# A change to a kernel

A Trainium2 kernel in Tile for eight cores. Each change is traced through the code before it is run; then its result is given, and at the end why.

## The inputs

From the reference program:

~~~python
D_MODEL = 2048
BATCH = 1
SEQ = 256
DEPTH = 1
HEAD_DIM = 64
ATTN_WIDTH = D_MODEL // 2
N_Q_HEADS = ATTN_WIDTH // HEAD_DIM
N_KV_HEADS = N_Q_HEADS // 4
GQA_GROUP = N_Q_HEADS // N_KV_HEADS
N_BRANCH = 3
CMP_LEN = 32
CMP_STRIDE = 16
CMP_OVERLAP = CMP_LEN // CMP_STRIDE
SLC_LEN = 64
SLC_TOPK = 16
WINDOW = 512
Q_BLOCK = 64
CONV_CHANNELS = D_MODEL - ATTN_WIDTH
CONV_TAPS = 31
D_MIX = ATTN_WIDTH + CONV_CHANNELS
D_FF = ((8 * D_MODEL // 3 + 255) // 256) * 256
FFN_CONV_TAPS = 3
N_BUCKETS = 32
MAX_DISTANCE = 128
NORM_EPS = 1e-6
NEG_INF = -1e30
Q_COLS = ATTN_WIDTH
KV_COLS = N_BRANCH * 2 * N_KV_HEADS * HEAD_DIM
GATE_COLS = N_BRANCH * N_Q_HEADS
CONV_IN_COLS = 2 * CONV_CHANNELS
IN_COLS = Q_COLS + KV_COLS + GATE_COLS + CONV_IN_COLS
kernel_name = "hymba_nsa_conformer_convffn"
_drawn_inputs = setup_float32
def setup_float32(seed: int = 0) -> dict:
    key = jax.random.key(0)
    ks = jax.random.split(key, 18)
    f32 = jnp.float32
    nrm = lambda k, shape, s: jax.random.normal(k, shape, f32) * s
    return {
        "x": nrm(ks[0], (BATCH, SEQ, D_MODEL), 1.0),
        "rel_bias": nrm(ks[1], (N_BUCKETS, N_Q_HEADS), 0.5),
        "mix_norm_g": 1.0 + nrm(ks[2], (DEPTH, D_MODEL), 0.02),
        "w_in": nrm(ks[3], (DEPTH, D_MODEL, IN_COLS), D_MODEL ** -0.5),
        "cmp_pos": nrm(ks[4], (DEPTH, 2, CMP_LEN, HEAD_DIM), 0.1),
        "cmp_w1": nrm(ks[5], (DEPTH, 2, CMP_LEN * HEAD_DIM, HEAD_DIM), (CMP_LEN * HEAD_DIM) ** -0.5),
        "cmp_w2": nrm(ks[6], (DEPTH, 2, HEAD_DIM, HEAD_DIM), HEAD_DIM ** -0.5),
        "conv_w": nrm(ks[7], (DEPTH, CONV_TAPS, CONV_CHANNELS), CONV_TAPS ** -0.5),
        "conv_b": nrm(ks[8], (DEPTH, CONV_CHANNELS), 0.01),
        "conv_ln_g": 1.0 + nrm(ks[9], (DEPTH, CONV_CHANNELS), 0.02),
        "conv_ln_b": nrm(ks[10], (DEPTH, CONV_CHANNELS), 0.01),
        "w_out": nrm(ks[11], (DEPTH, D_MIX, D_MODEL), D_MIX ** -0.5),
        "ffn_norm_g": 1.0 + nrm(ks[12], (DEPTH, D_MODEL), 0.02),
        "w_up": nrm(ks[13], (DEPTH, D_MODEL, 2 * D_FF), D_MODEL ** -0.5),
        "ffn_conv_w": nrm(ks[14], (DEPTH, FFN_CONV_TAPS, 2 * D_FF), FFN_CONV_TAPS ** -0.5),
        "ffn_conv_b": nrm(ks[15], (DEPTH, 2 * D_FF), 0.01),
        "w_down": nrm(ks[16], (DEPTH, D_FF, D_MODEL), D_FF ** -0.5),
        "final_norm_g": 1.0 + nrm(ks[17], (D_MODEL,), 0.02),
    }
def setup_float32(seed=0):
    import zlib
    import numpy as np
    out = dict(_drawn_inputs(seed))
    spreads = {}
    factors = {'mix_norm_g': 5.15,
     'conv_b': 19.758,
     'conv_ln_g': 18.777,
     'conv_ln_b': 38.337,
     'ffn_norm_g': 4.195,
     'ffn_conv_b': 21.42,
     'final_norm_g': 22.551,
     'cmp_pos': 3.05}
    for name, (base, spread) in spreads.items():
        noise = np.random.default_rng([zlib.crc32(name.encode()), seed]).standard_normal(out[name].shape)
        drawn = base * np.exp(spread * noise) if base else spread * noise
        out[name] = __import__('jax').numpy.asarray(drawn.astype(out[name].dtype))
    for name, factor in factors.items():
        out[name] = (out[name] * factor).astype(out[name].dtype)
    return out
def setup_inputs():
    return {k: jnp.asarray(v).astype(jnp.bfloat16) for k, v in setup_float32(0).items()}
~~~

## The kernel

This version passes the check below. Parts that the changes do not touch are left out, as marked.

~~~python
import math
import ml_dtypes
import numpy as np
import concourse.bass as bass
import concourse.tile as tile
from concourse import mybir
BF = mybir.dt.bfloat16
F32 = mybir.dt.float32
ALU = mybir.AluOpType
ACT = mybir.ActivationFunctionType
AX = mybir.AxisListType
GROUPS = [list(range(8))]
EPS = 1e-6
NEG = -1e30
D = 2048
KT = 16
QC = 128
KVC = 192
FFH = 704
NB = 32
def input_shard_spec():
    ax = ("core_a", "core_b", "hbm")
    return {
        "rel_bias": (None, ax),
        "conv_w": (None, None, ax),
        "conv_b": (None, ax),
        "conv_ln_g": (None, ax),
        "conv_ln_b": (None, ax),
        "w_down": (None, ax, None),
    }
def _buckets(dist):
    n = np.maximum(dist, 0)
    nf = np.maximum(n, 1).astype(np.float32)
    half = NB // 2
    ratio = np.log(nf / np.float32(half)).astype(np.float32) / np.float32(math.log(128 / half))
    large = np.minimum(half + (ratio * np.float32(NB - half)).astype(np.int32), NB - 1)
    return np.where(n < half, n, large)
def _const_bf16():
    c = np.zeros((128, 640), np.float32)
    c[:, 0:128] = np.eye(128)
    c[:, 128:256] = np.eye(128)[::-1]
    dist = 255 - np.arange(384)
    buck = _buckets(dist)
    for m in range(384):
        if dist[m] >= 0:
            c[buck[m], 256 + m] = 1.0
        else:
            c[32, 256 + m] = 1.0
    return c.astype(ml_dtypes.bfloat16)
def _const_f32():
    c = np.zeros((128, 132), np.float32)
    grp = np.arange(128) // 8
    c[:, 0:128] = (grp[:, None] == grp[None, :]).astype(np.float32) / 2048.0
    c[:, 128] = (np.arange(128) >= 31).astype(np.float32)
    c[:, 129] = EPS * 256.0
    return c
def kernel(tc: tile.TileContext, ins: dict, outs: list) -> None:
    nc = tc.nc
    V, S, G, T, Y = nc.vector, nc.scalar, nc.gpsimd, nc.tensor, nc.sync
    cb_d = nc.inline_tensor(_const_bf16(), name="const_b")
    cf_d = nc.inline_tensor(_const_f32(), name="const_f")
    rscr = nc.dram_tensor("rscr", [2, 384], BF)
    x_d = ins["x"][0]
    win = ins["w_in"][0].rearrange("(k p) n -> p k n", p=128)
    wup_d = ins["w_up"][0].rearrange("(k p) n -> p k n", p=128)
    out_d = outs[0][0]
    E_ = mybir.EngineType
    ORDERED = {E_.PE, E_.DVE, E_.Activation, E_.Pool, E_.SP}
# ... lines 69 to 72 left out
    ):
        def st(name, shape, dt=BF, tag=None, bufs=1):
            if tag:
                return sb.tile(shape, dt, name=name, tag=tag, bufs=bufs)
            return sb.tile(shape, dt, name=name)
        def bank(shape, dt=F32, name="bank"):
            return pp.tile(shape, dt, name=name, tag="bank")
        def mm(out, lhsT, rhs, start, stop):
            return T.matmul(out, lhsT=lhsT, rhs=rhs, start=start, stop=stop, skip_group_check=True)
        def gate_on(load, inst):
            tc.add_manual_dep(load.ins, inst.ins.name,
                              mybir.DependencyInfo(mybir.DependencyClass.Sync, mybir.DependencyReason.DATA),
                              reason="leave the DMA engines to the exchange")
        ident = st("ident", [128, 128])
        anti_t = st("anti", [128, 128])
        onehot_t = st("onehot", [33, 384])
        cf = st("cf", [128, 132], F32)
        anti = anti_t[:]
        onehot = onehot_t[:]
        blk = cf[:, 0:128]
        valid0 = cf[:, 128:129]
        kvm = st("kvm", [128, 2, KVC])
        kva = st("kva", [128, 2, 8 * KVC])
        stm = st("stm", [128, 12], F32)
        sta = st("sta", [128, 8, 12], F32)
        r1 = [st(f"r1_{j}", [128, 8, 256]) for j in range(2)]
# ... lines 99 to 107 left out
        with coll as cc, tc.manual_schedule(engines=ORDERED):
            xt = [st(f"x_{t}", [128, D], tag="xo", bufs=2) for t in range(2)]
            Y.dma_start(out=xt[0][:], in_=x_d[0:128, :])
            Y.dma_start(out=ident[:], in_=cb_d[:, 0:128])
            gmr = st("gmr", [16, 128])
            Y.dma_start(out=gmr[:], in_=ins["mix_norm_g"][0].rearrange("(k p) -> k p", p=128))
            Y.dma_start(out=xt[1][:], in_=x_d[128:256, :])
            pid = Y.partition_id()
            gpid = G.partition_id()
            vpid = V.partition_id()
            wkv = st("wkv", [128, KT, KVC + 48])
            for i in range(4):
                Y.dma_start(out=wkv[:, 4 * i:4 * i + 4, 0:KVC],
                            in_=win[:, 4 * i:4 * i + 4, bass.ds(pid * KVC + 1024, KVC)])
            Y.dma_start(out=anti, in_=cb_d[:, 128:256])
            wcv = st("wcv", [128, KT, 256], tag="wA")
            wcv_loads = []
            for i in range(4):
                for hh in range(2):
                    wcv_loads.append(
                        Y.dma_start(out=wcv[:, 4 * i:4 * i + 4, 128 * hh:128 * hh + 128],
                                    in_=win[:, 4 * i:4 * i + 4, bass.ds(pid * 128 + (2608 + 1024 * hh), 128)]))
            wq = st("wq", [128, KT, QC])
            for i in range(4):
                Y.dma_start(out=wq[:, 4 * i:4 * i + 4, :],
                            in_=win[:, 4 * i:4 * i + 4, bass.ds(pid * QC, QC)])
            Y.dma_start(out=wkv[:, :, KVC:KVC + 48], in_=win[:, :, 2560:2608])
            w1 = st("w1", [128, 32, 128], tag="wB")
            w2k = st("w2k", [128, 128])
            w2v = st("w2v", [128, 64])
            relx = st("relx", [33, 2])
            ssx = st("ssx", [128, 2, 2], F32)
            mh = st("mh", [128, 2], F32)
            qz = st("qz", [128, 2, 256])
            hs = st("hs", [128, 384])
            pc = st("pc", [128, 2, 128])
            act = st("act", [128, 6, 256])
            up = st("up", [128, 30 + 256])
            sc = st("sc", [128, 2, 2, 15], F32)
            onef = st("onef", [128, 128], F32)
            ones = st("ones", [128, 128])
            warm = st("warm", [128, 1], F32)
            V.memset(warm[:], 0.0)
            S.activation(out=warm[:], in_=warm[:], func=ACT.Exp)
            V.memset(relx[32:33, :], NEG)
            V.memset(w2k[:], 0.0)
            V.memset(w2v[:], 0.0)
            V.memset(ssx[:], 0.0)
            V.memset(mh[:], -0.5)
            V.memset(w1[:], 0.0)
            V.memset(qz[:], 0.0)
            V.memset(hs[:], 0.0)
            V.memset(pc[:], 0.0)
# ... lines 161 to 165 left out
            for i in range(2):
                Y.dma_start(out=w1[64 * i:64 * i + 64, :, 64 * i:64 * i + 64],
                            in_=ins["cmp_w1"][0, i].rearrange("(l d) e -> d l e", d=64))
            Y.dma_start(out=cf[:], in_=cf_d[:, :])
            wo = st("wo", [128, 2, D])
            for i in (1, 0):
                Y.dma_start(out=wo[:, i, :], in_=ins["w_out"][0, bass.ds(pid * 128 + 1024 * i, 128), :])
            xres = st("xres", [128, 2, 256])
            for j in range(2):
                Y.dma_start(out=xres[:, j, :],
                            in_=x_d[bass.ds(pid * 16 + 128 * j, 16), :].rearrange("a (c f) -> (a c) f", c=8))
            gff = st("gff", [128, 256])
            Y.dma_start(out=gff[:], in_=ins["ffn_norm_g"][0].rearrange("(c f) -> c f", c=8)
                        .unsqueeze(0).to_broadcast([16, 8, 256]))
            wup = st("wup", [128, KT, 2 * FFH])
            wup_loads = []
            for k in range(KT):
                for hh in range(2):
                    wup_loads.append(
                        Y.dma_start(out=wup[:, k, hh * FFH:(hh + 1) * FFH],
                                    in_=wup_d[:, k, bass.ds(pid * FFH + 5632 * hh, FFH)]))
            gfi = st("gfi", [128, 256])
            Y.dma_start(out=gfi[:], in_=ins["final_norm_g"][:].rearrange("(c f) -> c f", c=8)
                        .unsqueeze(0).to_broadcast([16, 8, 256]))
            cvr = st("cvr", [34, 128])
            posr = st("posr", [32, 2, 64])
            G.dma_start(out=relx[0:32, :], in_=ins["rel_bias"][:, :])
            G.dma_start(out=onehot, in_=cb_d[0:33, 256:640])
            G.dma_start(out=posr[:], in_=ins["cmp_pos"][0].rearrange("t l d -> l t d"))
            G.dma_start(out=cvr[0:31, :], in_=ins["conv_w"][0])
            G.dma_start(out=cvr[31:32, :], in_=ins["conv_b"][:, :])
            G.dma_start(out=cvr[32:33, :], in_=ins["conv_ln_g"][:, :])
            G.dma_start(out=cvr[33:34, :], in_=ins["conv_ln_b"][:, :])
            fcr = st("fcr", [4, 2 * FFH])
            gmT = st("gmT", [128, 16], F32)
            rsx = st("rsx", [128, 2], F32)
            rsh = st("rsh", [128, 2], F32)
            xj = st("xj", [128, D], tag="xno", bufs=2)
            xj2 = st("xj2", [128, D], tag="xno", bufs=2)
            xT = st("xT", [128, KT, 256])
            H = D // 2
            b0 = bank([128, 128], BF)
            xb = [[bank([128, 4, 128], BF) for _ in range(4)], [bank([128, 8, 128], BF) for _ in range(2)]]
            def xslot(t, k):
                return xb[0][k // 4][:, k % 4, :] if t == 0 else xb[1][k % 2][:, k // 2, :]
            def xpose(t):
                for k in range(KT):
                    T.transpose(xslot(t, k), xt[t][:, k * 128:(k + 1) * 128], ident[:])
            def evac(t):
                for k in range(KT):
                    b = xslot(t, k)
                    o = xT[:, k, t * 128:(t + 1) * 128]
                    if (k >= 12 if t == 0 else k % 2 == 0):
                        S.activation(out=o, in_=b, func=ACT.Copy, scale=gmT[:, k:k + 1])
                    else:
                        V.tensor_scalar(out=o, in0=b, scalar1=gmT[:, k:k + 1], scalar2=None, op0=ALU.mult)
            S.activation(out=xj[:], in_=xt[0][:], func=ACT.Square, accum_out=ssx[:, 0, 0:1])
            T.transpose(b0[:, 0:16], gmr[:], ident[0:16, 0:16])
            V.tensor_copy(gmT[:], b0[:, 0:16])
            xpose(0)
            evac(0)
            xpose(1)
            evac(1)
            brr = bank([2, 384])
            mm(brr[:], relx[:], onehot, True, True)
            rrow = st("rrow", [2, 384])
            S.copy(out=rrow[:], in_=brr[:])
            G.dma_start(out=rscr[:, :], in_=rrow[:])
            S.activation(out=xj2[:, 0:H], in_=xt[1][:, 0:H], func=ACT.Square, accum_out=ssx[:, 1, 0:1])
            V.scalar_tensor_tensor(out=xj2[:, H:], in0=xt[1][:, H:], scalar=1.0, in1=xt[1][:, H:],
                                   op0=ALU.mult, op1=ALU.mult, accum_out=ssx[:, 1, 1:2])
            ssm = st("ssm", [128, 2], F32)
            V.tensor_tensor(out=ssm[:], in0=ssx[:, :, 0], in1=ssx[:, :, 1], op=ALU.add)
            V.tensor_scalar(out=ssm[:], in0=ssm[:], scalar1=1.0 / D, scalar2=EPS, op0=ALU.mult, op1=ALU.add)
            G.tensor_tensor(out=rsx[:], in0=ssm[:], in1=mh[:], op=ALU.pow)
            bkv = [bank([128, KVC]) for _ in range(2)]
            for k in range(KT):
                for t in range(2):
                    mm(bkv[t][:], xT[:, k, t * 128:(t + 1) * 128], wkv[:, k, 0:KVC], k == 0, k == KT - 1)
            S.activation(out=kvm[:, 0, :], in_=bkv[0][:], func=ACT.Copy, scale=rsx[:, 0:1])
            last = V.tensor_scalar(out=kvm[:, 1, :], in0=bkv[1][:], scalar1=rsx[:, 1:2], scalar2=None, op0=ALU.mult)
            for ld in wcv_loads[4:]:
                gate_on(ld, last)
            inc = cc.remote_dma_broadcast_einops(
                kva[:].rearrange("p t (r f) -> p t r f", r=8), kvm[:], remote_sem=cc.sems[0],
                repeat="R p t f -> S p t R f")
            cc.wait_inc(cc.sems[0], inc, acquire=[kva[:]])
            rr = st("rr", [128, 2, 256])
            rap = rscr[:, :]
            G.dma_start(out=rr[:], in_=bass.AP(rap.tensor, 0, [[1, 128], [384, 2], [1, 256]]))
            G.tensor_scalar(out=rsh[:], in0=rsx[:], scalar1=0.5, scalar2=None, op0=ALU.mult)
            b1 = bank([128, 256], BF)
            T.transpose(b1[:, 0:34], cvr[:], ident[0:34, 0:34])
            cvT = st("cvT", [128, 34], F32)
            V.tensor_copy(cvT[:], b1[:, 0:34])
            G.dma_start(out=w2k[0:64, 0:64], in_=ins["cmp_w2"][0, 0])
            G.dma_start(out=w2k[0:64, 64:128], in_=ins["cmp_w2"][0, 0])
            G.dma_start(out=w2v[64:128, :], in_=ins["cmp_w2"][0, 1])
            for hh in range(2):
                G.dma_start(out=fcr[0:3, hh * FFH:(hh + 1) * FFH],
                            in_=ins["ffn_conv_w"][0, :, bass.ds(gpid * FFH + 5632 * hh, FFH)])
                G.dma_start(out=fcr[3:4, hh * FFH:(hh + 1) * FFH],
                            in_=ins["ffn_conv_b"][:, bass.ds(gpid * FFH + 5632 * hh, FFH)])
            dgr = st("dgr", [128, 2, 128], F32)
            brb = bank([128, 256])
            for t in range(2):
                V.tensor_scalar(out=dgr[:, t, :], in0=ident[:], scalar1=rsx[:, t:t + 1], scalar2=None, op0=ALU.mult)
                mm(brb[:, t * 128:(t + 1) * 128], onef[:], dgr[:, t, :], t == 0, True)
            rb = st("rb", [128, 256], F32)
            S.copy(out=rb[:], in_=brb[:])
            cvh = st("cvh", [128, 34], F32)
            V.tensor_scalar(out=cvh[:], in0=cvT[:], scalar1=0.5, scalar2=None, op0=ALU.mult)
            dg = st("dg", [128, 32, 128], tag="wC")
            for k in range(32):
                src = cvh if k < 31 else cvT
                if k % 16 >= 11:
                    S.activation(out=dg[:, k, :], in_=ident[:], func=ACT.Copy, scale=src[:, k:k + 1])
                else:
                    V.tensor_scalar(out=dg[:, k, :], in0=ident[:], scalar1=src[:, k:k + 1], scalar2=None, op0=ALU.mult)
            bcv = bank([128, 2, 256])
            def conv_mm(k0, k1):
                for k in range(k0, k1):
                    for hh in range(2):
                        mm(bcv[:, hh, :], wcv[:, k, hh * 128:(hh + 1) * 128], xT[:, k, :],
                           k == 0 and hh == 0, k == KT - 1)
            posT = st("posT", [128, 32])
            sel = st("sel", [128, 2, 8, 64])
            kvv = kva[:].rearrange("p t (k f) -> p t k f", k=6)
            hoff = (vpid // 2) * 64
            thg = st("thg", [128, 256])
            gr = st("gr", [128, 256], F32)
            ar = st("ar", [128, 256], F32)
            bk = bank([128, 3, 256], BF)
            kT = st("kT", [128, 2, 256])
            tokT = st("tokT", [128, 256])
            tp = st("tp", [128, 2, 15, 16])
            bq = bank([128, 256])
            T.transpose(b1[:, 64:96], posr[:].rearrange("l t d -> l (t d)"), ident[0:32, 0:32])
            V.tensor_copy(posT[:], b1[:, 64:96])
            conv_mm(0, 8)
            V.tensor_copy(sel[:, :, 2:6:2, :], kvv[:, :, 2:6:2, bass.ds(hoff, 64)])
            V.tensor_copy(sel[:, :, 3:6:2, :], kvv[:, :, 2:6:2, bass.ds(hoff, 64)])
            V.tensor_copy(sel[:, :, 0:2, :], kvv[:, :, 0:2, bass.ds(hoff, 64)])
            V.tensor_copy(sel[:, :, 6:8, :], kvv[:, :, 3:6:2, bass.ds(hoff, 64)])
            for i in (1, 2, 0):
                for t in range(2):
                    T.transpose(bk[:, i, t * 128:(t + 1) * 128],
                                sel[:, t, 2 * i:2 * i + 2, :].rearrange("p a b -> p (a b)"), ident[:])
            S.copy(out=kT[:], in_=bk[:, 1:3, :])
            S.copy(out=tokT[:], in_=bk[:, 0, :])
            for i in range(2):
                V.tensor_tensor(out=tp[:, i], in0=tokT[:, 16 * i:16 * i + 240].rearrange("p (n l) -> p n l", l=16),
                                in1=posT[:, 16 * i:16 * i + 16].unsqueeze(1).to_broadcast([128, 15, 16]), op=ALU.add)
            conv_mm(8, 16)
            V.tensor_tensor(out=gr[:], in0=bcv[:, 1, :], in1=rb[:], op=ALU.mult)
            S.activation(out=thg[:], in_=gr[:], func=ACT.Tanh, scale=0.5)
            V.tensor_tensor(out=ar[:], in0=bcv[:, 0, :], in1=rb[:], op=ALU.mult)
            V.scalar_tensor_tensor(out=up[:, 30:], in0=thg[:], scalar=1.0, in1=ar[:], op0=ALU.add, op1=ALU.mult)
            bs0 = bank([128, 2, 2, 128])
            bs1 = [bank([128, 2, 256]) for _ in range(2)]
            for h in range(2):
                for i in range(2):
                    mm(bs0[:, h, i, :], anti, rr[:, h, 128:256], h == 0 and i == 0, False)
            for h in range(2):
                for i in range(2):
                    mm(bs1[h][:, i, :], anti, rr[:, h, :], i == 0, False)
            for k in range(KT):
                mm(bq[:], wq[:, k, :], xT[:, k, :], k == 0, k == KT - 1)
            for h in range(2):
                V.scalar_tensor_tensor(out=qz[64 * h:64 * h + 64, h, :], in0=bq[64 * h:64 * h + 64, :], scalar=0.125,
                                       in1=rb[64 * h:64 * h + 64, :], op0=ALU.mult, op1=ALU.mult)
            bg = bank([128, 2, 48])
            for t in range(2):
                for k in range(KT):
                    mm(bg[:, t, :], xT[:, k, t * 128:(t + 1) * 128], wkv[:, k, KVC:KVC + 48], t == 0 and k == 0,
                       k == KT - 1)
            for h in range(2):
                mm(bs0[:, h], qz[:, h, 0:128], kT[:, :, 0:128], False, True)
            for h in range(2):
                mm(bs1[h][:], qz[:, h, 128:256], kT[:], False, True)
            bcn = bank([128, 2, 128])
            def taps(t):
                for k in range(31):
                    mm(bcn[:, t, :], up[:, t * 128 + k:t * 128 + k + 128], dg[:, k, :], t == 0 and k == 0, False)
                mm(bcn[:, t, :], ones[:], dg[:, 31, :], False, True)
            taps(0)
            bh = bank([128, 15])
            for l in range(32):
                mm(bh[:], w1[:, l, :], tp[:, l // 16, :, l % 16], l == 0, l == 31)
            nm = st("nm", [128, 2, 2, 2], F32)
            nmc = st("nmc", [128, 2, 2], F32)
            sm = st("sm", [128, 2, 2, 2], F32)
            smc = st("smc", [128, 2, 2], F32)
            p1 = st("p1", [128, 2, 2, 256])
            p0 = st("p0", [128, 2, 2, 128])
            tg = st("tg", [128, 2, 48], F32)
            gate = st("gate", [128, 2, 2, 3], F32)
            V.tensor_reduce(out=nm[:, 0], in_=bs0[:], axis=AX.X, op=ALU.max, negate=True)
            for h in range(2):
                V.tensor_reduce(out=nm[:, 1, h], in_=bs1[h][:], axis=AX.X, op=ALU.max, negate=True)
            def exps(t, h):
                for i in range(2):
                    src = bs1[h][:, i, :] if t else bs0[:, h, i, :]
                    dst = p1[:, h, i, :] if t else p0[:, h, i, :]
                    S.activation(out=dst, in_=src, func=ACT.Exp, bias=nm[:, t, h, i:i + 1],
                                 accum_out=sm[:, t, h, i:i + 1])
            th = st("th", [128, 15], F32)
            gv = gate[:].rearrange("p t h b -> p t (h b)")
            cfs = st("cfs", [128, 2, 2, 2], F32)
            cfc = st("cfc", [128, 2, 2], F32)
# ... lines 376 to 379 left out
            bsc = bank([128, 2, 2, 16])
            def scale_p(t, eng):
                V.reciprocal(cfs[:, t], sm[:, t])
                V.tensor_tensor(out=cfs[:, t], in0=cfs[:, t], in1=gate[:, t, :, 1:3], op=ALU.mult)
                for h in range(2):
                    for i in range(2):
                        dst = p1[:, h, i, :] if t else p0[:, h, i, :]
                        eng.tensor_scalar(out=dst, in0=dst, scalar1=cfs[:, t, h, i:i + 1], scalar2=None, op0=ALU.mult)
            for t in range(2):
                S.activation(out=tg[:, t, :], in_=bg[:, t, :], func=ACT.Tanh, scale=rsh[:, t:t + 1])
            exps(0, 0)
            exps(0, 1)
            V.tensor_copy(gv, tg[:, :, bass.ds(vpid * 6, 6)])
            V.tensor_scalar(out=gv, in0=gv, scalar1=0.5, scalar2=0.5, op0=ALU.mult, op1=ALU.add)
            V.tensor_scalar(out=gate[:, 0, :, 0], in0=gate[:, 0, :, 0], scalar1=valid0, scalar2=None, op0=ALU.mult)
            V.bn_stats(out=stm[:, 0:6], in_=bcn[:, 0, :])
            S.activation(out=th[:], in_=bh[:], func=ACT.Tanh, scale=0.5)
            V.scalar_tensor_tensor(out=hs[:].rearrange("p (a b) -> p a b", b=192)[:, :, 0:15],
                                   in0=th[:].unsqueeze(1).to_broadcast([128, 2, 15]), scalar=1.0,
                                   in1=bh[:].unsqueeze(1).to_broadcast([128, 2, 15]), op0=ALU.add, op1=ALU.mult)
            exps(1, 0)
            mm(bkc[:, 0, 0:15], w2k[:], hs[:, 0:15], True, True)
            for i in range(2):
                mm(bkc[:, 1 + i, :], hs[:, 128 * i:128 * i + 128], w2v[:], False, True)
            S.mul(kcT[:], bkc[:, 0, 0:15], 0.5)
            S.mul(vc[:], bkc[:, 1:3, :], 0.5)
            exps(1, 1)
            for h in range(2):
                for t, (o, n) in enumerate(((159, 7), (31, 15))):
                    mm(bsc[:, t, h, 0:n], anti, rr[:, h, o::16], h == 0 and t == 0, False)
                    mm(bsc[:, t, h, 0:n], qz[:, h, t * 128:(t + 1) * 128], kcT[:, 0:n], False, True)
            taps(1)
            V.bn_stats(out=stm[:, 6:12], in_=bcn[:, 1, :])
            inc = cc.remote_dma_broadcast_einops(sta[:], stm[:], remote_sem=cc.sems[1], repeat="R p f -> S p R f")
            cc.wait_inc(cc.sems[1], inc, acquire=[sta[:]])
            scale_p(0, V)
            for t, n in ((0, 7), (1, 15)):
                V.tensor_reduce(out=nmc[:, t, :], in_=bsc[:, t, :, 0:n], axis=AX.X, op=ALU.max, negate=True)
            for t, n in ((0, 7), (1, 15)):
                V.tensor_tensor(out=sc[:, t, :, 0:n], in0=bsc[:, t, :, 0:n],
                                in1=nmc[:, t].unsqueeze(2).to_broadcast([128, 2, n]), op=ALU.add)
            S.activation(out=ec[:], in_=sc[:], func=ACT.Exp)
            scale_p(1, V)
            V.tensor_reduce(out=smc[:], in_=ec[:], axis=AX.X, op=ALU.add)
            V.reciprocal(cfc[:], smc[:])
            V.tensor_tensor(out=cfc[:], in0=cfc[:], in1=gate[:, :, :, 0], op=ALU.mult)
            V.tensor_tensor(out=pc[:].rearrange("p t (h n) -> p t h n", n=64)[:, :, :, 0:15], in0=ec[:],
                            in1=cfc[:].unsqueeze(3).to_broadcast([128, 2, 2, 15]), op=ALU.mult)
            bt0 = bank([128, 2, 2, 128], BF)
            pt0 = st("pt0", [128, 2, 2, 128])
            for h in range(2):
                for i in range(2):
                    T.transpose(bt0[:, h, i, :], p0[:, h, i, :], ident[:])
            S.copy(out=pt0[:], in_=bt0[:])
            pt1 = []
            for h in range(2):
                b = bank([128, 2, 2, 128], BF)
                for i in range(2):
                    for s in range(2):
                        T.transpose(b[:, i, s, :], p1[:, h, i, s * 128:(s + 1) * 128], ident[:])
                p = st(f"pt1_{h}", [128, 2, 2, 128])
                (V.tensor_copy if h else S.copy)(out=p[:], in_=b[:])
                pt1.append(p)
            bct = bank([128, 2, 128], BF)
            pct = st("pct", [128, 2, 128])
            for t in range(2):
                T.transpose(bct[:, t, :], pc[:, t, :], ident[:])
            S.copy(out=pct[:], in_=bct[:])
            bo = [bank([128, 128]) for _ in range(2)]
# ... lines 449 to 516 left out
            sum_first = []
            def sum1(j):
                mm(bx[j][:], ident[:], xres[:, j, :], True, False)
                for r in range(8):
                    i_ = mm(bx[j][:], ident[:], r1[j][:, r, :], False, r == 7)
                    if r == 0:
                        sum_first.append(i_)
                S.activation(out=junk[:], in_=bx[j][:], func=ACT.Square, accum_out=ss1[:, j:j + 1])
            def norm1(j):
                J = slice(j, j + 1)
                mm(bm[j][:], blk, ss1[:, J], True, True)
                V.tensor_scalar(out=ms1[:, J], in0=bm[j][:], scalar1=EPS, scalar2=None, op0=ALU.add)
                G.tensor_tensor(out=rs1[:, J], in0=ms1[:, J], in1=mh[:, 0:1], op=ALU.pow)
                V.scalar_tensor_tensor(out=h2[:, j, :], in0=bx[j][:], scalar=rs1[:, J], in1=gff[:],
                                       op0=ALU.mult, op1=ALU.mult)
            def send1(j):
                for b in range(2):
                    T.transpose(bht[j][:, b, :], h2[:, j, b * 128:(b + 1) * 128], ident[:])
                i_ = V.tensor_copy(h2m[j][:].rearrange("p (c b a) -> p c b a", c=8, b=2),
                                   bht[j][:].rearrange("p b (a c) -> p c b a", c=8))
                S.copy(out=x1b[:, j, :], in_=bx[j][:])
                inc = cc.remote_dma_broadcast_einops(h2a[:, j], h2m[j][:], remote_sem=cc.sems[(4, 9)[j]],
                                                     repeat="R p f -> S p R f")
                cc.wait_inc(cc.sems[(4, 9)[j]], inc, acquire=[h2a[:, j]])
                return i_
            sum1(0)
            norm1(0)
            sum1(1)
            send1(0)
            norm1(1)
            last = send1(1)
            for ld in wup_loads[12:16]:
                gate_on(ld, sum_first[1])
            for ld in wup_loads[16:]:
                gate_on(ld, last)
            wmx = st("wmx", [128, KT, 128])
            def wmx_copy(k):
                for hh in range(2):
                    V.tensor_copy(wmx[:, k:k + 4, 64 * hh:64 * hh + 64],
                                  wup[:, k:k + 4, hh * FFH + 640:hh * FFH + 704])
# ... lines 557 to 559 left out
            for k in range(6):
                n = 128 if k < 5 else 64
                Y.dma_start(out=wd[k][0:n, :], in_=ins["w_down"][0, k * 128:k * 128 + n, :])
            h2v = h2a[:].rearrange("p j r (k a) -> p k j r a", k=16)
# ... lines 564 to 567 left out
            uo[(5, 0)] = (ub[5][:, 0, :], True)
            def up_mm(i, hh, k, j=None):
                if i < 5:
                    w = wup[:, k, hh * FFH + i * 128:hh * FFH + (i + 1) * 128]
                else:
                    w = wmx[:, k, :]
                o, first = uo[(i, hh)]
                r = h2v[:, k]
                if j is not None:
                    o, r = o[:, j * 128:(j + 1) * 128], h2v[:, k, j]
                mm(o, w, r, k == 0 and first and j != 1, k == KT - 1)
            KA = 8
# ... lines 580 to 585 left out
            def tap(i, hh, n):
                src = uo[(i, hh)][0]
                c = sb.tile([128, 256], F32, name=f"c{hh}", tag=f"c{hh}", bufs=2)
                S.activation(out=c[:], in_=src, func=ACT.Identity, scale=fT[:, n, 2:3], bias=fT[:, n, 3:4])
                V.scalar_tensor_tensor(out=c[:, 1:], in0=src[:, 0:255], scalar=fT[:, n, 1:2], in1=c[:, 1:],
                                       op0=ALU.mult, op1=ALU.add)
                V.scalar_tensor_tensor(out=c[:, 2:], in0=src[:, 0:254], scalar=fT[:, n, 0:1], in1=c[:, 2:],
                                       op0=ALU.mult, op1=ALU.add)
                return c
            for i in order:
                sg = sb.tile([128, 256], F32, name="sg", tag="sg", bufs=2)
# ... lines 597 to 616 left out
            fo = st("fo", [128, 2, 256])
            def down_mm(bd, j, c, ks, first, last):
                for k in ks:
                    mm(bd[c][:], act[:, k, j * 128:(j + 1) * 128], wd[k][:, c * 512:(c + 1) * 512], k == first, k == last)
            def down_out(bd, j, c):
                (V.tensor_copy if c % 2 else S.copy)(out=o2[j][:, c * 512:(c + 1) * 512], in_=bd[c][:])
            def down_send(j):
                inc = cc.remote_dma_broadcast_einops(
                    r2[j][:], o2[j][:], remote_sem=cc.sems[5 + j],
                    rearrange="R (S a) (c f) -> S (a c) R f", sizes={"a": 16, "c": 8})
                cc.wait_inc(cc.sems[5 + j], inc, acquire=[r2[j][:]])
            def sum2(j):
                b = bank([128, 256])
                b2 = bank([128, 1])
                mm(b[:], ident[:], x1b[:, j, :], True, False)
                for r in range(8):
                    mm(b[:], ident[:], r2[j][:, r, :], False, r == 7)
                S.activation(out=junk[:], in_=b[:], func=ACT.Square, accum_out=ss2[:, j:j + 1])
                return b, b2
            def norm2(j, b, b2):
                mm(b2[:], blk, ss2[:, j:j + 1], True, True)
                V.tensor_scalar(out=ms2[:, j:j + 1], in0=b2[:], scalar1=EPS, scalar2=None, op0=ALU.add)
                G.tensor_tensor(out=rs2[:, j:j + 1], in0=ms2[:, j:j + 1], in1=mh[:, 0:1], op=ALU.pow)
                V.scalar_tensor_tensor(out=fo[:, j, :], in0=b[:], scalar=rs2[:, j:j + 1], in1=gfi[:], op0=ALU.mult,
                                       op1=ALU.mult)
                inc = cc.remote_dma_broadcast_einops(fa[j][:], fo[:, j, :], remote_sem=cc.sems[7 + j],
                                                     repeat="R p f -> S p R f")
                cc.wait_inc(cc.sems[7 + j], inc, acquire=[fa[j][:]])
                Y.dma_start(out=out_d[j * 128:(j + 1) * 128, :].rearrange("(r a) (c f) -> (a c) r f", r=8, c=8),
                            in_=fa[j][:])
# ... lines 647 to 667 left out
~~~

## The check

Each version is built for the chip and then run in the instruction-level simulator with its race detector on. The run must end, and the outputs must be finite and agree with the reference within bounds. A version can fail by a data race, a semaphore race, a deadlock, NaN or inf, wrong values, a read of memory that it has not written, or a refusal by the build. The simulator fills memory that was never written with NaN and refuses most reads of bytes that still belong to an earlier tile. Tile gives a tile its slot at its first write; tiles of one tag take their slots in the order in which the code first writes them, while other ready work may be reordered; a deadlock over slots is found when the kernel is built.

## Change 1, to the kernel above

~~~diff
--- before.py
+++ after.py
@@ -111,15 +111,20 @@
             Y.dma_start(out=ident[:], in_=cb_d[:, 0:128])
             gmr = st("gmr", [16, 128])
             Y.dma_start(out=gmr[:], in_=ins["mix_norm_g"][0].rearrange("(k p) -> k p", p=128))
+            Y.dma_start(out=onehot, in_=cb_d[0:33, 256:640])
             Y.dma_start(out=xt[1][:], in_=x_d[128:256, :])
             pid = Y.partition_id()
             gpid = G.partition_id()
             vpid = V.partition_id()
-            wkv = st("wkv", [128, KT, KVC + 48])
+            wkv = st("wkv", [128, KT, KVC])
             for i in range(4):
-                Y.dma_start(out=wkv[:, 4 * i:4 * i + 4, 0:KVC],
+                Y.dma_start(out=wkv[:, 4 * i:4 * i + 4, :],
                             in_=win[:, 4 * i:4 * i + 4, bass.ds(pid * KVC + 1024, KVC)])
             Y.dma_start(out=anti, in_=cb_d[:, 128:256])
+            wq = st("wq", [128, KT, QC])
+            for i in range(4):
+                Y.dma_start(out=wq[:, 4 * i:4 * i + 4, :],
+                            in_=win[:, 4 * i:4 * i + 4, bass.ds(pid * QC, QC)])
             wcv = st("wcv", [128, KT, 256], tag="wA")
             wcv_loads = []
             for i in range(4):
@@ -127,11 +132,8 @@
                     wcv_loads.append(
                         Y.dma_start(out=wcv[:, 4 * i:4 * i + 4, 128 * hh:128 * hh + 128],
                                     in_=win[:, 4 * i:4 * i + 4, bass.ds(pid * 128 + (2608 + 1024 * hh), 128)]))
-            wq = st("wq", [128, KT, QC])
-            for i in range(4):
-                Y.dma_start(out=wq[:, 4 * i:4 * i + 4, :],
-                            in_=win[:, 4 * i:4 * i + 4, bass.ds(pid * QC, QC)])
-            Y.dma_start(out=wkv[:, :, KVC:KVC + 48], in_=win[:, :, 2560:2608])
+            wg = st("wg", [128, KT, 6])
+            Y.dma_start(out=wg[:], in_=win[:, :, bass.ds(pid * 6 + 2560, 6)])
             w1 = st("w1", [128, 32, 128], tag="wB")
             w2k = st("w2k", [128, 128])
             w2v = st("w2v", [128, 64])
@@ -190,7 +192,6 @@
             cvr = st("cvr", [34, 128])
             posr = st("posr", [32, 2, 64])
             G.dma_start(out=relx[0:32, :], in_=ins["rel_bias"][:, :])
-            G.dma_start(out=onehot, in_=cb_d[0:33, 256:640])
             G.dma_start(out=posr[:], in_=ins["cmp_pos"][0].rearrange("t l d -> l t d"))
             G.dma_start(out=cvr[0:31, :], in_=ins["conv_w"][0])
             G.dma_start(out=cvr[31:32, :], in_=ins["conv_b"][:, :])
@@ -205,9 +206,9 @@
             xT = st("xT", [128, KT, 256])
             H = D // 2
             b0 = bank([128, 128], BF)
-            xb = [[bank([128, 4, 128], BF) for _ in range(4)], [bank([128, 8, 128], BF) for _ in range(2)]]
+            xb = [[bank([128, 4, 128], BF) for _ in range(4)], [bank([128, 6, 128], BF) for _ in range(3)]]
             def xslot(t, k):
-                return xb[0][k // 4][:, k % 4, :] if t == 0 else xb[1][k % 2][:, k // 2, :]
+                return xb[0][k // 4][:, k % 4, :] if t == 0 else xb[1][k // 6][:, k % 6, :]
             def xpose(t):
                 for k in range(KT):
                     T.transpose(xslot(t, k), xt[t][:, k * 128:(k + 1) * 128], ident[:])
@@ -215,7 +216,7 @@
                 for k in range(KT):
                     b = xslot(t, k)
                     o = xT[:, k, t * 128:(t + 1) * 128]
-                    if (k >= 12 if t == 0 else k % 2 == 0):
+                    if (k >= 12 if t == 0 else k < 6):
                         S.activation(out=o, in_=b, func=ACT.Copy, scale=gmT[:, k:k + 1])
                     else:
                         V.tensor_scalar(out=o, in0=b, scalar1=gmT[:, k:k + 1], scalar2=None, op0=ALU.mult)
@@ -224,13 +225,13 @@
             V.tensor_copy(gmT[:], b0[:, 0:16])
             xpose(0)
             evac(0)
-            xpose(1)
-            evac(1)
             brr = bank([2, 384])
             mm(brr[:], relx[:], onehot, True, True)
             rrow = st("rrow", [2, 384])
             S.copy(out=rrow[:], in_=brr[:])
             G.dma_start(out=rscr[:, :], in_=rrow[:])
+            xpose(1)
+            evac(1)
             S.activation(out=xj2[:, 0:H], in_=xt[1][:, 0:H], func=ACT.Square, accum_out=ssx[:, 1, 0:1])
             V.scalar_tensor_tensor(out=xj2[:, H:], in0=xt[1][:, H:], scalar=1.0, in1=xt[1][:, H:],
                                    op0=ALU.mult, op1=ALU.mult, accum_out=ssx[:, 1, 1:2])
@@ -244,7 +245,7 @@
                     mm(bkv[t][:], xT[:, k, t * 128:(t + 1) * 128], wkv[:, k, 0:KVC], k == 0, k == KT - 1)
             S.activation(out=kvm[:, 0, :], in_=bkv[0][:], func=ACT.Copy, scale=rsx[:, 0:1])
             last = V.tensor_scalar(out=kvm[:, 1, :], in0=bkv[1][:], scalar1=rsx[:, 1:2], scalar2=None, op0=ALU.mult)
-            for ld in wcv_loads[4:]:
+            for ld in wcv_loads[1:]:
                 gate_on(ld, last)
             inc = cc.remote_dma_broadcast_einops(
                 kva[:].rearrange("p t (r f) -> p t r f", r=8), kvm[:], remote_sem=cc.sems[0],
@@ -276,12 +277,16 @@
             cvh = st("cvh", [128, 34], F32)
             V.tensor_scalar(out=cvh[:], in0=cvT[:], scalar1=0.5, scalar2=None, op0=ALU.mult)
             dg = st("dg", [128, 32, 128], tag="wC")
-            for k in range(32):
-                src = cvh if k < 31 else cvT
-                if k % 16 >= 11:
-                    S.activation(out=dg[:, k, :], in_=ident[:], func=ACT.Copy, scale=src[:, k:k + 1])
-                else:
-                    V.tensor_scalar(out=dg[:, k, :], in0=ident[:], scalar1=src[:, k:k + 1], scalar2=None, op0=ALU.mult)
+            def diag(eng, k0, k1):
+                for k in range(k0, k1):
+                    src = cvh if k < 31 else cvT
+                    if eng is S:
+                        S.activation(out=dg[:, k, :], in_=ident[:], func=ACT.Copy, scale=src[:, k:k + 1])
+                    else:
+                        V.tensor_scalar(out=dg[:, k, :], in0=ident[:], scalar1=src[:, k:k + 1], scalar2=None,
+                                        op0=ALU.mult)
+            diag(S, 0, 10)
+            diag(V, 10, 21)
             bcv = bank([128, 2, 256])
             def conv_mm(k0, k1):
                 for k in range(k0, k1):
@@ -302,25 +307,22 @@
             bq = bank([128, 256])
             T.transpose(b1[:, 64:96], posr[:].rearrange("l t d -> l (t d)"), ident[0:32, 0:32])
             V.tensor_copy(posT[:], b1[:, 64:96])
-            conv_mm(0, 8)
+            for k in range(KT):
+                mm(bq[:], wq[:, k, :], xT[:, k, :], k == 0, k == KT - 1)
+            for h in range(2):
+                V.scalar_tensor_tensor(out=qz[64 * h:64 * h + 64, h, :], in0=bq[64 * h:64 * h + 64, :], scalar=0.125,
+                                       in1=rb[64 * h:64 * h + 64, :], op0=ALU.mult, op1=ALU.mult)
             V.tensor_copy(sel[:, :, 2:6:2, :], kvv[:, :, 2:6:2, bass.ds(hoff, 64)])
             V.tensor_copy(sel[:, :, 3:6:2, :], kvv[:, :, 2:6:2, bass.ds(hoff, 64)])
             V.tensor_copy(sel[:, :, 0:2, :], kvv[:, :, 0:2, bass.ds(hoff, 64)])
             V.tensor_copy(sel[:, :, 6:8, :], kvv[:, :, 3:6:2, bass.ds(hoff, 64)])
+            diag(V, 21, 25)
             for i in (1, 2, 0):
                 for t in range(2):
                     T.transpose(bk[:, i, t * 128:(t + 1) * 128],
                                 sel[:, t, 2 * i:2 * i + 2, :].rearrange("p a b -> p (a b)"), ident[:])
             S.copy(out=kT[:], in_=bk[:, 1:3, :])
             S.copy(out=tokT[:], in_=bk[:, 0, :])
-            for i in range(2):
-                V.tensor_tensor(out=tp[:, i], in0=tokT[:, 16 * i:16 * i + 240].rearrange("p (n l) -> p n l", l=16),
-                                in1=posT[:, 16 * i:16 * i + 16].unsqueeze(1).to_broadcast([128, 15, 16]), op=ALU.add)
-            conv_mm(8, 16)
-            V.tensor_tensor(out=gr[:], in0=bcv[:, 1, :], in1=rb[:], op=ALU.mult)
-            S.activation(out=thg[:], in_=gr[:], func=ACT.Tanh, scale=0.5)
-            V.tensor_tensor(out=ar[:], in0=bcv[:, 0, :], in1=rb[:], op=ALU.mult)
-            V.scalar_tensor_tensor(out=up[:, 30:], in0=thg[:], scalar=1.0, in1=ar[:], op0=ALU.add, op1=ALU.mult)
             bs0 = bank([128, 2, 2, 128])
             bs1 = [bank([128, 2, 256]) for _ in range(2)]
             for h in range(2):
@@ -329,36 +331,26 @@
             for h in range(2):
                 for i in range(2):
                     mm(bs1[h][:, i, :], anti, rr[:, h, :], i == 0, False)
-            for k in range(KT):
-                mm(bq[:], wq[:, k, :], xT[:, k, :], k == 0, k == KT - 1)
-            for h in range(2):
-                V.scalar_tensor_tensor(out=qz[64 * h:64 * h + 64, h, :], in0=bq[64 * h:64 * h + 64, :], scalar=0.125,
-                                       in1=rb[64 * h:64 * h + 64, :], op0=ALU.mult, op1=ALU.mult)
-            bg = bank([128, 2, 48])
+            for h in range(2):
+                mm(bs0[:, h], qz[:, h, 0:128], kT[:, :, 0:128], False, True)
+            for h in range(2):
+                mm(bs1[h][:], qz[:, h, 128:256], kT[:], False, True)
+            conv_mm(0, 16)
+            bg = bank([128, 2, 6])
             for t in range(2):
                 for k in range(KT):
-                    mm(bg[:, t, :], xT[:, k, t * 128:(t + 1) * 128], wkv[:, k, KVC:KVC + 48], t == 0 and k == 0,
-                       k == KT - 1)
-            for h in range(2):
-                mm(bs0[:, h], qz[:, h, 0:128], kT[:, :, 0:128], False, True)
-            for h in range(2):
-                mm(bs1[h][:], qz[:, h, 128:256], kT[:], False, True)
+                    mm(bg[:, t, :], xT[:, k, t * 128:(t + 1) * 128], wg[:, k, :], t == 0 and k == 0, k == KT - 1)
             bcn = bank([128, 2, 128])
             def taps(t):
                 for k in range(31):
                     mm(bcn[:, t, :], up[:, t * 128 + k:t * 128 + k + 128], dg[:, k, :], t == 0 and k == 0, False)
                 mm(bcn[:, t, :], ones[:], dg[:, 31, :], False, True)
-            taps(0)
-            bh = bank([128, 15])
-            for l in range(32):
-                mm(bh[:], w1[:, l, :], tp[:, l // 16, :, l % 16], l == 0, l == 31)
             nm = st("nm", [128, 2, 2, 2], F32)
             nmc = st("nmc", [128, 2, 2], F32)
             sm = st("sm", [128, 2, 2, 2], F32)
             smc = st("smc", [128, 2, 2], F32)
             p1 = st("p1", [128, 2, 2, 256])
             p0 = st("p0", [128, 2, 2, 128])
-            tg = st("tg", [128, 2, 48], F32)
             gate = st("gate", [128, 2, 2, 3], F32)
             V.tensor_reduce(out=nm[:, 0], in_=bs0[:], axis=AX.X, op=ALU.max, negate=True)
             for h in range(2):
@@ -385,41 +377,54 @@
                     for i in range(2):
                         dst = p1[:, h, i, :] if t else p0[:, h, i, :]
                         eng.tensor_scalar(out=dst, in0=dst, scalar1=cfs[:, t, h, i:i + 1], scalar2=None, op0=ALU.mult)
-            for t in range(2):
-                S.activation(out=tg[:, t, :], in_=bg[:, t, :], func=ACT.Tanh, scale=rsh[:, t:t + 1])
             exps(0, 0)
             exps(0, 1)
-            V.tensor_copy(gv, tg[:, :, bass.ds(vpid * 6, 6)])
+            for i in range(2):
+                V.tensor_tensor(out=tp[:, i], in0=tokT[:, 16 * i:16 * i + 240].rearrange("p (n l) -> p n l", l=16),
+                                in1=posT[:, 16 * i:16 * i + 16].unsqueeze(1).to_broadcast([128, 15, 16]), op=ALU.add)
+            diag(V, 25, 32)
+            exps(1, 0)
+            V.tensor_tensor(out=gr[:], in0=bcv[:, 1, :], in1=rb[:], op=ALU.mult)
+            S.activation(out=thg[:], in_=gr[:], func=ACT.Tanh, scale=0.5)
+            V.tensor_tensor(out=ar[:], in0=bcv[:, 0, :], in1=rb[:], op=ALU.mult)
+            V.scalar_tensor_tensor(out=up[:, 30:], in0=thg[:], scalar=1.0, in1=ar[:], op0=ALU.add, op1=ALU.mult)
+            taps(0)
+            bh = bank([128, 15])
+            for l in range(32):
+                mm(bh[:], w1[:, l, :], tp[:, l // 16, :, l % 16], l == 0, l == 31)
+            exps(1, 1)
+            for t in range(2):
+                S.activation(out=gv[:, t, :], in_=bg[:, t, :], func=ACT.Tanh, scale=rsh[:, t:t + 1])
             V.tensor_scalar(out=gv, in0=gv, scalar1=0.5, scalar2=0.5, op0=ALU.mult, op1=ALU.add)
             V.tensor_scalar(out=gate[:, 0, :, 0], in0=gate[:, 0, :, 0], scalar1=valid0, scalar2=None, op0=ALU.mult)
+            scale_p(0, V)
+            scale_p(1, V)
             V.bn_stats(out=stm[:, 0:6], in_=bcn[:, 0, :])
             S.activation(out=th[:], in_=bh[:], func=ACT.Tanh, scale=0.5)
             V.scalar_tensor_tensor(out=hs[:].rearrange("p (a b) -> p a b", b=192)[:, :, 0:15],
                                    in0=th[:].unsqueeze(1).to_broadcast([128, 2, 15]), scalar=1.0,
                                    in1=bh[:].unsqueeze(1).to_broadcast([128, 2, 15]), op0=ALU.add, op1=ALU.mult)
-            exps(1, 0)
             mm(bkc[:, 0, 0:15], w2k[:], hs[:, 0:15], True, True)
             for i in range(2):
                 mm(bkc[:, 1 + i, :], hs[:, 128 * i:128 * i + 128], w2v[:], False, True)
             S.mul(kcT[:], bkc[:, 0, 0:15], 0.5)
             S.mul(vc[:], bkc[:, 1:3, :], 0.5)
-            exps(1, 1)
             for h in range(2):
                 for t, (o, n) in enumerate(((159, 7), (31, 15))):
                     mm(bsc[:, t, h, 0:n], anti, rr[:, h, o::16], h == 0 and t == 0, False)
                     mm(bsc[:, t, h, 0:n], qz[:, h, t * 128:(t + 1) * 128], kcT[:, 0:n], False, True)
             taps(1)
-            V.bn_stats(out=stm[:, 6:12], in_=bcn[:, 1, :])
+            bn1 = V.bn_stats(out=stm[:, 6:12], in_=bcn[:, 1, :])
             inc = cc.remote_dma_broadcast_einops(sta[:], stm[:], remote_sem=cc.sems[1], repeat="R p f -> S p R f")
             cc.wait_inc(cc.sems[1], inc, acquire=[sta[:]])
-            scale_p(0, V)
+            for ld in wup_loads[0:14]:
+                gate_on(ld, bn1)
             for t, n in ((0, 7), (1, 15)):
                 V.tensor_reduce(out=nmc[:, t, :], in_=bsc[:, t, :, 0:n], axis=AX.X, op=ALU.max, negate=True)
             for t, n in ((0, 7), (1, 15)):
                 V.tensor_tensor(out=sc[:, t, :, 0:n], in0=bsc[:, t, :, 0:n],
                                 in1=nmc[:, t].unsqueeze(2).to_broadcast([128, 2, n]), op=ALU.add)
             S.activation(out=ec[:], in_=sc[:], func=ACT.Exp)
-            scale_p(1, V)
             V.tensor_reduce(out=smc[:], in_=ec[:], axis=AX.X, op=ALU.add)
             V.reciprocal(cfc[:], smc[:])
             V.tensor_tensor(out=cfc[:], in0=cfc[:], in1=gate[:, :, :, 0], op=ALU.mult)
@@ -545,7 +550,7 @@
             send1(0)
             norm1(1)
             last = send1(1)
-            for ld in wup_loads[12:16]:
+            for ld in wup_loads[14:16]:
                 gate_on(ld, sum_first[1])
             for ld in wup_loads[16:]:
                 gate_on(ld, last)
~~~

### Trace

1. Hunks in diff order.
   - `onehot` load moves from the G queue to Y, before `xt[1]`.
   - `wkv` shrinks to [128,16,192].
   - The `wq` loads move before `wcv`.
   - New `wg` [128,16,6] takes 6 gate columns at `pid * 6 + 2560`.
   - `xb[1]` becomes three banks of [128,6,128], and the `evac(1)` split becomes `k < 6`.
   - `brr`/`rrow`/`rscr` move before `xpose(1)`.
   - The `wcv` gate widens to `[1:]`.
   - `dg` is built by `diag` in four calls.
   - `bq`/`qz` move up, and the `bs0`/`bs1` work goes before `conv_mm(0, 16)`.
   - `bg` becomes [128,2,6].
   - `tp`, `gr`, `up`, `taps(0)`, `bh`, `exps` and `scale_p` are reordered.
   - `tg` is removed; Tanh writes `gv`.
   - `wup_loads[0:14]` are gated on `bn1`, and `[14:16]` stay on `sum_first[1]`.

2. Is `onehot` in place before its first read? Its reader is `mm(brr[:], relx[:], onehot, True, True)`. The Y load writes [33,384], the whole tile. `relx[0:32]` comes from the first G load, and row 32 from `V.memset(relx[32:33, :], NEG)`. All are issued ahead in program order without waiting on PE, so `brr` cannot stall `xpose(1)` for ever.

3. `xslot(1, k)`: k=0 gives bank 0 slot 0, k=5 bank 0 slot 5, k=6 bank 1 slot 0, k=15 bank 2 slot 3. A bank holds 6*128*2 = 1536 bytes, under 2 KiB. Every slot that is read was transposed under the same function. ACT reads k 0..5, bank 0 only; DVE reads k 6..15, banks 1 and 2. The two readers never share a bank; the Trainium skill's PSUM page makes even read against read on a bank and quadrant at once a collision. PE against a reader within one tile is ordered by Tile.

4. Slots of tag "bank". The pool's `bufs` line is left out; PSUM has eight banks. First writes run `b0`, four `xb[0]`, `brr`, three `xb[1]`: nine. The ninth needs one release, and `b0` was last read by `V.tensor_copy(gmT[:], b0[:, 0:16])`, which precedes `evac(0)` on DVE. `bkv` (two) then reuses `xb[0]` banks, freed by `evac(0)`.

5. Later first writes: `b1`, `brb`, `bq`, `bk`, `bs0`, two `bs1`, `bcv`, `bg`, `bcn`, `bh`, `bkc`, `bsc`. By `bcv`, `b1` is freed by the `posT` copy, `brb` by `rb`, `bq` by `qz`, `bk` by `tokT`; all those readers stand earlier on ACT or DVE than anything waiting for `bcv`. First written from `bs0` on are `bs0`, `bs1` x2, `bcv`, `bg`, `bcn`, `bh`, `bkc`: eight. `bsc` is the ninth. `bs0` ends with `exps(0, 1)`, `bcv` with `ar`, and `bh` with the `hs` write, which the `bkc` matmul already needs. None waits on `bsc`, so a slot comes free. (`bkc`'s tile() line is left out; its writes are printed.)

6. Can the reordered engines wait in a ring?
   - PE: `bq`, `bk` transposes, bias, scores, `conv_mm(0, 16)`, `bg`, `taps(0)`, `bh`, `bkc`, `bsc`, `taps(1)`.
   - DVE: `diag` 10..20, `posT`, `qz`, `sel`, `diag` 21..24, `nm`, `tp`, `diag` 25..31, `gr`, `ar`, `up`, gate arithmetic, `scale_p` 0 and 1, `bn_stats`, `hs`.
   - ACT: `rb`, `diag` 0..9, `kT`, `tokT`, `exps(0, *)`, `exps(1, 0)`, `thg`, `exps(1, 1)`, Tanh into `gv`, `th`.

   DVE at `nm` needs scores, which need `kT` and `qz`, both earlier. `thg` needs `gr`, before which DVE waits only for `nm` and `tokT`. `scale_p(1, V)` needs `sm[:, 1]` from `exps(1, 1)`, which needs `nm` alone. `taps(1)` waits for the first `bn_stats` on the shared bank, and that needs only `taps(0)`. No ring.

7. Are all diagonals written? 0..9, 10..20, 21..24 and 25..31 cover 32 with no gap. k=31 still takes `cvT`, the others `cvh`. All four calls precede `taps(0)`. `tp` is written before `bh` reads it; `up[:, 30:]` before `taps(0)`. The writer of `up[:, 0:30]` is not in a printed line; the change leaves it alone.

8. Gate values. Formerly columns 2560..2607 were computed and `bass.ds(vpid * 6, 6)` picked; now `pid * 6 + 2560` loads those six directly. For core 7: 2602..2607, in range. `gv[:, t, :]` is [128,6], matching `bg[:, t, :]`. `bg` start is set only at t=0, k=0; that clears the whole bank's bits, so t=1, k=0 overwrites its own columns 6..11. The fp32 `rsh` scale is written on G earlier. `tg` has no printed reader left, and `wkv[:, k, 0:KVC]` fits the new width. The DMA has 12-byte runs, 128*16 = 2048 in all, far below 65,535 per engine. Space shrinks: 1536 bytes less for `wkv`, 384 less for `tg`, 192 more for `wg`.

9. Do the gates deadlock the SP order? `wcv_loads[1]` waits for `last`, which needs `xT`, `wkv` and `rsx`. Their loads (`xt`, `ident`, `gmr`, `onehot`, `wkv`) all stand before it on Y, and `wq` too. `wg`, `w1`, `cf`, `wo` queue behind it, and none feeds `last`: `valid0` and `blk` from `cf` are read later.

10. `wup_loads[0]` waits for `bn1`. Behind it sit the other `wup` loads, `gfi` and `wd`. `bn1` needs `taps(1)`, `up`, `wcv`, and on the in-order engines `w1`, `wg`, `cf`, `rr`, `w2k`: Y loads before `wup`, or G loads. Could an exchange ride SP behind it? The earlier version already blocked `wup_loads[12]` on `sum_first[1]`, which reads exchanged `r1`, yet ended; so the `kva` exchange cannot queue behind `wup` on SP. Indices 0..13 and 14..15 join without gap.

11. Operands: `qz` takes one PSUM and one SBUF input on matching partitions; `tp` has two SBUF inputs starting at partition 0; Tanh reads PSUM and writes fp32 SBUF. The `qz` memset precedes its writes on DVE. The softmax scaling of `p0`/`p1` comes after both the `exps` and the gate, before the transposes. Score banks keep bias with start first, then `False`, with no other group in those banks.

12. Forecast: no fault found. The riskiest places are the wider gates on the in-order SP queue and the ninth bank. The first is closed by every Y load that `bn1` needs standing ahead of `wup`; the second by `exps(0, 1)` and `ar` releasing banks before `bsc`. The remaining doubt lies in left-out lines. The version is expected to pass.

Verdict before the run: it passes the check (chance of passing: 88 in 100).

### Result

The version passed the check.

## Why change 1 passed

A near version read memory that it had not written, or went out of bounds:

~~~text
concourse.bass_interp.WorkerFailure: Worker process crashed during simulation: 1 (exit code 1), 2 (exit code 1), 3 (exit code 1), 4 (exit code 1), 5 (exit code 1), 6 (exit code 1), 7 (exit code 1), 8 (exit code 1)
Worker 1 raised RuntimeError: Attempt to read data for sbuf tensor up_168 (id: 40) accessed memory that's partially uninitialized
(The other workers' errors are in this exception's `raised`, and on stderr.)
~~~

From that version to this one:

~~~diff
--- before.py
+++ after.py
@@ -346,9 +346,4 @@
                     mm(bcn[:, t, :], up[:, t * 128 + k:t * 128 + k + 128], dg[:, k, :], t == 0 and k == 0, False)
                 mm(bcn[:, t, :], ones[:], dg[:, 31, :], False, True)
-            taps(0)
-            bh = bank([128, 15])
-            for l in range(32):
-                mm(bh[:], w1[:, l, :], tp[:, l // 16, :, l % 16], l == 0, l == 31)
-            taps(1)
             nm = st("nm", [128, 2, 2, 2], F32)
             nmc = st("nmc", [128, 2, 2], F32)
@@ -394,4 +389,8 @@
             V.tensor_tensor(out=ar[:], in0=bcv[:, 0, :], in1=rb[:], op=ALU.mult)
             V.scalar_tensor_tensor(out=up[:, 30:], in0=thg[:], scalar=1.0, in1=ar[:], op0=ALU.add, op1=ALU.mult)
+            taps(0)
+            bh = bank([128, 15])
+            for l in range(32):
+                mm(bh[:], w1[:, l, :], tp[:, l // 16, :, l % 16], l == 0, l == 31)
             exps(1, 1)
             for t in range(2):
@@ -415,4 +414,5 @@
                     mm(bsc[:, t, h, 0:n], anti, rr[:, h, o::16], h == 0 and t == 0, False)
                     mm(bsc[:, t, h, 0:n], qz[:, h, t * 128:(t + 1) * 128], kcT[:, 0:n], False, True)
+            taps(1)
             bn1 = V.bn_stats(out=stm[:, 6:12], in_=bcn[:, 1, :])
             inc = cc.remote_dma_broadcast_einops(sta[:], stm[:], remote_sem=cc.sems[1], repeat="R p f -> S p R f")
~~~

The place that the near version broke is the trace order of the conv taps against their sources. `taps(t)` reads `up[:, t * 128 + k:t * 128 + k + 128]` and `dg[:, 0:32]`; the `bh` loop reads `tp`. In the passing version `V.scalar_tensor_tensor(out=up[:, 30:], ...)`, the `tp` adds and `diag(V, 25, 32)` all stand above `taps(0)`, and `taps(1)` comes later still. Tile records dependencies from the access history in the order the code issues instructions, so each read then waits for its writer.

The near version had `taps(0)`, the `bh` loop and `taps(1)` straight after the definition of `taps`, above those writers. No earlier write of `up[:, 30:]` existed for the reads to wait for; the later write could only be ordered after them. The run stopped at "sbuf tensor up_168 ... partially uninitialized". "Partially" likely means that `up[:, 0:30]` was filled by a left-out line while columns 30 to 285 were not. `tp` and `dg[:, 25:32]` were also unwritten there; no message names them.

The rule comes from the check's message and from how Tile traces dependencies.

On a chip. No chip run of this version is shown, and a pass in the simulator leaves that open.

The trace in hindsight. Step 7 decided it: "`up[:, 30:]` before `taps(0)`", with `tp` and all 32 diagonals. Step 12 ranked the SP gates and the ninth bank higher instead.

Step 6 has three false words. "DVE waits only for `nm` and `tokT`" before `gr`: `qz` waits for `bq` and `rb`, and `sel` for the `kva` count. `exps(1, 1)` "needs `nm` alone": it also reads `bs1[1]`, and ACT reaches it behind `thg`. The first `bn_stats` "needs only `taps(0)`": in DVE order it follows `scale_p(1, V)`, hence `exps(1, 1)` and the gate Tanh. No ring results.

Steps 4 and 5 rested on the unseen pool line and `bkc`, step 7 on the unseen `up[:, 0:30]` writer, step 10 on an inference about SP; the pass settles these for the simulator.

To carry over. When a change moves matmul blocks or the vector work that feeds them in a Tile kernel, check for every operand, slice by slice, that its writer stands above the read in the code, since a write issued later orders nothing before the read.
